# A change to a kernel

A Trainium2 kernel in Tile for eight cores. Each change is traced through the code before it is run; then its result is given, and at the end why.

## The inputs

From the reference program:

~~~python
D_MODEL = 1024
BATCH = 1
SEQ = 512
DEPTH = 1
SB_HEADS = 8
SB_HEAD_DIM = 64
SB_BLOCK = 128
DN_HEADS = 4
DN_KEY_DIM = 128
DN_VALUE_DIM = 128
DN_CONV = 4
DN_CHUNK = 64
D_FF = 2816
N_MOD = 9
EPS = 1e-6
SB_W = SB_HEADS * SB_HEAD_DIM
DN_QK_W = DN_HEADS * DN_KEY_DIM
DN_V_W = DN_HEADS * DN_VALUE_DIM
IN_SPLITS = (SB_W, SB_W, SB_W, DN_QK_W, DN_QK_W, DN_V_W, DN_V_W, DN_HEADS, DN_HEADS, D_MODEL, D_MODEL)
IN_WIDTH = 3 * SB_W + 2 * DN_QK_W + 2 * DN_V_W + 2 * DN_HEADS + 2 * D_MODEL
kernel_name = "hybrid_stickbreak_gdn_macaron_adaln"
_drawn_inputs = setup_float32
def setup_float32(seed: int = 0) -> dict:
    key = jax.random.key(0)
    ks = jax.random.split(key, 24)
    nrm = lambda k, shape, fan_in: jax.random.normal(k, shape, jnp.float32) * (fan_in ** -0.5)
    gain = lambda k, shape: 1.0 + 0.02 * jax.random.normal(k, shape, jnp.float32)
    dt = jnp.exp(jax.random.uniform(ks[14], (DEPTH, DN_HEADS), jnp.float32, np.log(1e-3), np.log(1e-1)))
    return {
        "x": jax.random.normal(ks[0], (BATCH, SEQ, D_MODEL), jnp.float32),
        "c": jax.random.normal(ks[1], (BATCH, D_MODEL), jnp.float32),
        "w_ada": nrm(ks[2], (DEPTH, D_MODEL, N_MOD * D_MODEL), D_MODEL),
        "b_ada": 0.02 * jax.random.normal(ks[3], (DEPTH, N_MOD * D_MODEL), jnp.float32),
        "g_ffn1": gain(ks[4], (DEPTH, D_MODEL)),
        "w_ffn1_in": nrm(ks[5], (DEPTH, D_MODEL, 2 * D_FF), D_MODEL),
        "w_ffn1_out": nrm(ks[6], (DEPTH, D_FF, D_MODEL), D_FF),
        "g_mix": gain(ks[7], (DEPTH, D_MODEL)),
        "w_in": nrm(ks[8], (DEPTH, D_MODEL, IN_WIDTH), D_MODEL),
        "g_q_sb": gain(ks[9], (DEPTH, SB_HEAD_DIM)),
        "g_k_sb": gain(ks[10], (DEPTH, SB_HEAD_DIM)),
        "w_conv": nrm(ks[11], (DEPTH, DN_CONV, 2 * DN_QK_W + DN_V_W), DN_CONV),
        "a_log": jnp.log(jax.random.uniform(ks[12], (DEPTH, DN_HEADS), jnp.float32, 1.0, 16.0)),
        "dt_bias": dt + jnp.log(-jnp.expm1(-dt)),
        "g_dn_out": gain(ks[13], (DEPTH, DN_VALUE_DIM)),
        "w_up_sb": nrm(ks[15], (DEPTH, SB_W, D_MODEL), SB_W),
        "w_up_dn": nrm(ks[16], (DEPTH, DN_V_W, D_MODEL), DN_V_W),
        "w_out": nrm(ks[17], (DEPTH, D_MODEL, D_MODEL), D_MODEL),
        "g_ffn2": gain(ks[18], (DEPTH, D_MODEL)),
        "w_ffn2_in": nrm(ks[19], (DEPTH, D_MODEL, 2 * D_FF), D_MODEL),
        "w_ffn2_out": nrm(ks[20], (DEPTH, D_FF, D_MODEL), D_FF),
    }
def setup_float32(seed=0):
    import zlib
    import numpy as np
    out = dict(_drawn_inputs(seed))
    spreads = {}
    factors = {'g_ffn1': 6.603,
     'g_mix': 5.443,
     'g_q_sb': 32.003,
     'g_k_sb': 32.314,
     'g_dn_out': 24.198,
     'g_ffn2': 21.437}
    for name, (base, spread) in spreads.items():
        noise = np.random.default_rng([zlib.crc32(name.encode()), seed]).standard_normal(out[name].shape)
        drawn = base * np.exp(spread * noise) if base else spread * noise
        out[name] = __import__('jax').numpy.asarray(drawn.astype(out[name].dtype))
    for name, factor in factors.items():
        out[name] = (out[name] * factor).astype(out[name].dtype)
    return out
def setup_inputs():
    return {k: jnp.asarray(v).astype(jnp.bfloat16) for k, v in setup_float32(0).items()}
~~~

## The kernel

This version passes the check below. Parts that the changes do not touch are left out, as marked.

~~~python
import numpy as np
import ml_dtypes
import concourse.bass as bass
import concourse.tile as tile
from concourse import mybir
bf = mybir.dt.bfloat16
f32 = mybir.dt.float32
AF = mybir.ActivationFunctionType
ALU = mybir.AluOpType
ACT_E = mybir.EngineType.Activation
SP_E = mybir.EngineType.SP
G8 = [list(range(8))]
EPS = 1e-6
FK = [(0, 128), (128, 128), (256, 96)]
def input_shard_spec():
    ax = ("core_a", "core_b", "hbm")
    return {
        "w_ffn1_out": (None, ax, None),
        "w_ada": (None, ax, None),
        "c": (None, ax),
    }
BANKS = dict(
    pma=[0], pmb=[4], tp=[1, 2, 3, 4], rp=[5], pB=[7], rp2=[4], hp=[4], pab=[0, 5, 6, 1], pa=[2], pb=[3],
    po=[0, 5, 6, 1, 2, 3, 0, 5], pr=[6, 1], pq=[4], pf=[2, 3, 6], wps=[5], wpt=[1],
    pba=[1], pk0=[0], pk1=[4], pk2=[5], pqk=[7], pvz=[6], pgb=[2], pgc=[1], pc=[3], pss=[1], pkk=[4],
    pD0=[1], pD1=[4], pP=[2, 0], ptk=[7], pkq=[5], ptv=[3], pqn=[3], pks=[7], prr=[5], pvt=[3],
    zp=[7, 6, 0], lp=[6, 7, 0], pY=[2, 1], pM=[4], pE=[2], pS=[1], pO=[3], pf_=[4], pys=[2],
    pus=[6, 0], pud=[4, 2], pw=[7, 3], po3=[7, 4, 0], pws=[4, 6])
def _consts():
    i = np.arange(128)
    ident = np.eye(128)
    incl = (i[:, None] <= i[None, :]) * 1.0
    ut = (i[:, None] > i[None, :]) * 1.0
    blk = ((i[:, None] // 64) == (i[None, :] // 64)) * 1.0
    sel = np.zeros((128, 128))
    sel[64 + np.arange(64), np.arange(64)] = 1.0
    nmask = np.where(i[:, None] < i[None, :], 0.0, -1e30)
    lv = []
    for b in (1, 2, 4, 8, 16, 32, 64):
        jb, ib = i[:, None] // b, i[None, :] // b
        lv.append(-1.0 * ((jb % 2 == 0) & (ib == jb + 1)))
    arr = np.concatenate([ident, incl, ut, blk, sel, nmask] + lv + [ident] * 4 + [-ident], axis=1)
    return arr.astype(ml_dtypes.bfloat16), incl.astype(np.float32)
def kernel(tc, ins, outs):
    nc = tc.nc
    V, S, P, T = nc.vector, nc.scalar, nc.gpsimd, nc.tensor
    out = outs[0]
    cb_np, cf_np = _consts()
    cb_d = nc.inline_tensor(cb_np, name="cst_b")
    cf_d = nc.inline_tensor(cf_np, name="cst_f")
    with tc.sbuf_pool(name="sb", bufs=1) as pool, tc.psum_pool(name="ps", bufs=1) as pp, \
            tc.manual_schedule(engines={ACT_E, SP_E, mybir.EngineType.PE, mybir.EngineType.DVE}):
        def st(shape, dt, name, tag=None):
            return pool.tile(shape, dt, name=name, tag=tag or name)
        uses = {}
        def ps(shape, dt, name):
            seq = BANKS[name]
            uses[name] = uses.get(name, -1) + 1
            return pp.tile(shape, dt, name=name, tag="b%d" % seq[uses[name] % len(seq)])
        def mm(o, l, r, a, z, skip=False):
            T.matmul(o, lhsT=l, rhs=r, start=a, stop=z, skip_group_check=skip)
        def keep_warm(rhs, n, name="wps"):
            wps = ps([128, 512], f32, name)
            for _ in range(n):
                mm(wps[:, 0:rhs.shape[1]], rhs[:, 0:128], rhs, True, True)
        def after(load, trig):
            tc.add_manual_dep(load.ins, trig.ins.name,
                              mybir.DependencyInfo(mybir.DependencyClass.Sync, mybir.DependencyReason.DATA),
                              reason="load yields the DMA queues to the exchange")
        D = nc.sync.dma_start
        S.preload_act_table_set("natural_log_exp_and_others")
        ccol = st([128, 1], bf, "ccol")
        D(out=ccol[:], in_=ins["c"].rearrange("o p -> p o"))
        wa = st([128, 9216], bf, "wa", "t_wa")
        D(out=wa[:, 0:2048], in_=ins["w_ada"][0][:, 0:2048])
        cb = st([128, cb_np.shape[1]], bf, "cb")
        ident = cb[:, 0:128]
        m_incl, m_ut, m_blk, m_sel, m_neg = (cb[:, 128 * k:128 * k + 128] for k in range(1, 6))
        lvm = [cb[:, 768 + 128 * k:896 + 128 * k] for k in range(7)]
        ident4 = cb[:, 768 + 896:768 + 896 + 512]
        nident = cb[:, 2176:2304]
        xt = st([128, 4, 1024], bf, "xt", "t_xt")
        xsrc = ins["x"][0].rearrange("(b p) d -> p b d", p=128)
        S.dma_start(out=cb[:, 0:128], in_=cb_d[:, 0:128])
        D(out=xt[:, 0], in_=xsrc[:, 0])
        S.dma_start(out=xt[:, 1], in_=xsrc[:, 1])
        D(out=xt[:, 2], in_=xsrc[:, 2])
        S.dma_start(out=xt[:, 3], in_=xsrc[:, 3])
        rows = st([96, 128], bf, "rows")
        rows2 = st([14, 128], bf, "rows2")
        for k, n in enumerate(("g_ffn1", "g_mix", "g_ffn2")):
            D(out=rows[8 * k:8 * k + 8], in_=ins[n][0].rearrange("(k p) -> k p", p=128))
        D(out=rows[24:96], in_=ins["b_ada"][0].rearrange("(k p) -> k p", p=128))
        pid = nc.sync.partition_id()
        h = pid // 2
        par = pid % 2
        oth = (1 - par) * 64
        w1 = st([128, 8, 2, 352], bf, "w1", "t_w")
        w1s = ins["w_ffn1_in"][0].rearrange("(k p) n -> p k n", p=128)
        w1o = st([128, 3, 1024], bf, "w1o", "t_wo")
        nhalf = st([128, 4], f32, "nhalf")
        phalf = st([128, 4], f32, "phalf")
        ones = st([128, 128], bf, "ones")
        onesf = st([128, 128], f32, "onesf")
        epst = st([128, 1], f32, "epst")
        one1 = st([128, 1], f32, "one1")
        epf = st([128, 1], f32, "epf")
        V.memset(ones[:], 1.0)
        V.memset(epst[:], EPS)
        V.memset(one1[:], 1.0)
        V.memset(onesf[:], 1.0)
        P.memset(phalf[:], 0.5)
        P.memset(epf[:], 16.0 * 128.0 * EPS * EPS)
        zeros = st([128, 512], bf, "zeros")
        P.memset(zeros[:], 0.0)
        cs = st([128, 4], f32, "cs")
        chl = st([128, 2], bf, "chl")
        S.activation(cs[:, 0:1], ccol[:], AF.Exp, scale=-1.0)
        V.tensor_scalar(cs[:, 1:2], cs[:, 0:1], 1.0, None, op0=ALU.add)
        V.reciprocal(cs[:, 2:3], cs[:, 1:2])
        V.tensor_tensor(cs[:, 3:4], cs[:, 2:3], ccol[:], op=ALU.mult)
        V.tensor_copy(chl[:, 0:1], cs[:, 3:4])
        V.tensor_tensor(chl[:, 1:2], cs[:, 3:4], chl[:, 0:1], op=ALU.subtract)
        def ada(b0, b1, name):
            nb = b1 - b0
            pm = ps([128, nb, 2], f32, "pm" + name)
            for b in range(nb):
                mm(pm[:, b], wa[:, 128 * (b0 + b):128 * (b0 + b) + 128], chl[:], True, True)
            mine = st([128, nb], f32, "mm" + name)
            V.tensor_reduce(mine[:], pm[:], axis=mybir.AxisListType.X, op=ALU.add)
            every = st([128, 8, nb], f32, "me" + name)
            with tc.collective(replica_groups=G8, shared_outs=[every[:]], sems=1) as cc:
                inc = cc.remote_dma_broadcast_einops(every[:], mine[:], remote_sem=cc.sems[0],
                                                     repeat="R p f -> S p R f")
                cc.wait_inc(cc.sems[0], inc, acquire=[every[:]])
                trig = cc.last_trigger
            return every, trig
        def ada_sum(every, nb, name):
            red = st([128, nb], f32, "mr" + name)
            V.tensor_reduce(red[:], every[:].rearrange("p r b -> p b r"), axis=mybir.AxisListType.X, op=ALU.add)
            return red
        ev0, trig_a = ada(0, 16, "a")
        for q in range(4):
            for ab in (0, 1):
                dl = D(out=w1[:, 2 * q:2 * q + 2, ab],
                       in_=w1s[:, 2 * q:2 * q + 2, bass.ds(pid * 352 + 2816 * ab, 352)])
                if q == 0 and ab == 0:
                    after(dl, trig_a)
        D(out=w1o[:, 0:2], in_=ins["w_ffn1_out"][0][0:256].rearrange("(k p) n -> p k n", p=128))
        D(out=w1o[0:96, 2], in_=ins["w_ffn1_out"][0][256:352])
        D(out=wa[:, 2048:9216], in_=ins["w_ada"][0][:, 2048:9216])
        D(out=cb[:, 128:], in_=cb_d[:, 128:])
# ... lines 153 to 172 left out
        wqk = st([128, 8, 128], bf, "wqk")
        wr = st([128, 8, 2, 128], bf, "wr")
        D(out=wba[:, :, 0:1], in_=wsrc[:, :, bass.ds(h + 3584, 1)])
        D(out=wba[:, :, 1:2], in_=wsrc[:, :, bass.ds(h + 3588, 1)])
# ... lines 177 to 183 left out
        def sqv(b, o, n, col):
            V.scalar_tensor_tensor(junk[:, 1, o:o + n], xt[:, b, o:o + n], 1.0, xt[:, b, o:o + n],
                                   op0=ALU.mult, op1=ALU.mult, accum_out=ss[:, col:col + 1])
        def gains(red, b0, jsh, jsc, gofs, name):
            g = st([128, 8], f32, "g" + name)
            t = st([128, 16], f32, "gt_" + name)
            V.tensor_tensor(t[:, 0:8], red[:, 8 * jsc - b0:8 * jsc - b0 + 8], vecs[:, 24 + 8 * jsc:32 + 8 * jsc], op=ALU.add)
            V.scalar_tensor_tensor(g[:], t[:, 0:8], 1.0, vecs[:, gofs:gofs + 8], op0=ALU.add, op1=ALU.mult)
            V.tensor_tensor(t[:, 8:16], red[:, 8 * jsh - b0:8 * jsh - b0 + 8], vecs[:, 24 + 8 * jsh:32 + 8 * jsh], op=ALU.add)
            return g, t[:, 8:16]
        S.activation(junk[:, 0], xt[:, 0], AF.Square, accum_out=ss[:, 0:1])
# ... lines 195 to 197 left out
        sqv(2, 512, 512, 4)
        V.tensor_tensor(ss[:, 2:3], ss[:, 2:3], ss[:, 4:5], op=ALU.add)
        rp = ps([128, 128], bf, "rp")
        tps = []
# ... lines 202 to 216 left out
        def scale_x(k):
            if k % 2:
                S.activation(u1[:, k], tps[k // 2][:, k % 2], AF.Copy, scale=g1[:, k:k + 1])
            else:
                V.tensor_scalar(u1[:, k], tps[k // 2][:, k % 2], g1[:, k:k + 1], None, op0=ALU.mult)
        def split(v, name):
            t = st([128, 8, 2], bf, name)
            V.tensor_copy(t[:, :, 0], v)
            V.tensor_tensor(t[:, :, 1], v, t[:, :, 0], op=ALU.subtract)
            return t
        def shift_mm(w, sh, name):
            o = st([128, 3, 2], f32, name)
            pws = ps([128, 3, 2, 2], f32, "pws")
            for m, (c, wd) in enumerate(FK):
                for ab in (0, 1):
                    for k in range(8):
                        mm(pws[0:wd, m, ab], w[:, k, ab, c:c + wd], sh[:, k], k == 0, k == 7, True)
            V.tensor_reduce(o[:, 0:2], pws[:, 0:2], axis=mybir.AxisListType.X, op=ALU.add)
            V.tensor_reduce(o[0:96, 2], pws[0:96, 2], axis=mybir.AxisListType.X, op=ALU.add)
            return o
        for k in range(4):
            scale_x(k)
        rxh = st([128, 2, 4], bf, "rxh")
        V.tensor_copy(rxh[:, 0], rx[:])
        V.tensor_tensor(rxh[:, 1], rx[:], rxh[:, 0], op=ALU.subtract)
        dgx = st([128, 2, 4, 128], bf, "dgx", "t_ggb")
        for i in (0, 1):
# ... lines 244 to 249 left out
        def rb1():
            pB = ps([128, 512], f32, "pB")
            for i in (0, 1):
                mm(pB[:], ones[:], dgx[:, i].rearrange("p b t -> p (b t)"), i == 0, i == 1)
            S.copy(rB[:, 0:256], pB[:, 0:256])
            V.tensor_copy(rB[:, 256:512], pB[:, 256:512])
            S.preload_act_table_set("silu_and_others")
        def ffn(uk, win, wout, name, mid=None, late=None, gate=None):
            hid = st([128, 3, 512], bf, "hid" + name, "t_hid")
            sil = st([128, 3, 512], f32, "sil" + name, "t_sil")
            def act(m, w, pa, pb):
                t = st([128, 2, 512], f32, "tg%d" % m, "t_part%d" % (m % 2))
                V.tensor_tensor(t[0:w, 0], pa[0:w], rB[0:w], op=ALU.mult)
                S.activation(sil[0:w, m], t[0:w, 0], AF.Silu, bias=ws1[0:w, m, 0:1])
                V.tensor_tensor(t[0:w, 1], pb[0:w], rB[0:w], op=ALU.mult)
                V.scalar_tensor_tensor(hid[0:w, m], t[0:w, 1], ws1[0:w, m, 1:2], sil[0:w, m],
                                       op0=ALU.add, op1=ALU.mult)
            acc = [ps([128, 512], f32, "pab") for _ in range(4)]
            for k in range(8):
# ... lines 269 to 314 left out
        def bcn(ap, n=4):
            return ap.unsqueeze(2).to_broadcast([128, n, 64])
        def rsum(i, recvs, gate, hprev, hn):
            pr = ps([128, 4, 64], f32, "pr")
            for r in range(8):
                mm(pr[:], ident, recvs[i][:, r], r == 0, r == 7)
            if gate is None:
                V.tensor_tensor(hn[:, 4 * i:4 * i + 4], pr[:], hprev[:, 4 * i:4 * i + 4], op=ALU.add)
                return
            t = st([128, 4, 64], f32, "rt" + hn.name, "t_rt%d" % i)
            V.tensor_tensor(t[:], pr[:], bcn(gate[:, 4 * i:4 * i + 4]), op=ALU.mult)
            V.tensor_tensor(hn[:, 4 * i:4 * i + 4], t[:], hprev[:, 4 * i:4 * i + 4], op=ALU.add)
        def norm_gather(hn, g, s, name, produce):
            sq = st([128, 8, 64], bf, "sq" + name, "t_sq")
# ... lines 329 to 343 left out
            for i in (0, 1):
                sl = slice(4 * i, 4 * i + 4)
                V.tensor_tensor(hg[:, sl], hg[:, sl], rb[:].unsqueeze(1).to_broadcast([128, 4, 64]), op=ALU.mult)
                V.tensor_tensor(un[i][:], hg[:, sl], bcn(s[:, sl]), op=ALU.add)
            keep_warm(un[1][:].rearrange("p n t -> p (n t)"), 8)
            trig = None
            with tc.collective(replica_groups=G8, shared_outs=[ug[0][:], ug[1][:]], sems=2) as cc:
                for i in (0, 1):
# ... lines 352 to 355 left out
                    trig = cc.last_trigger
            return (lambda k: ug[k // 4][:, :, k % 4]), ug, trig
        h0 = st([128, 8, 64], f32, "h0")
        md = {}
        def gate_half(j):
            g = st([128, 8], f32, "gt%d" % j)
            V.tensor_tensor(g[:], md["r1"][:, 8 * j - 16:8 * j - 8], vecs[:, 24 + 8 * j:32 + 8 * j], op=ALU.add)
            V.tensor_scalar(g[:], g[:], 0.5, None, op0=ALU.mult)
            return g
        def late1():
            md["r1"] = ada_sum(md["ev"], 56, "b")
            md["gt1"] = gate_half(2)
            md["2"] = gains(md["r1"], 16, 3, 4, 8, "2")
        def mid1():
            md["ev"] = ada(16, 72, "b")[0]
        rc1, trg1 = ffn(lambda k: u1[:, k], w1, w1o, "1", mid=mid1, late=late1)
        dl = D(out=wkq[:, :, 2, 0:64], in_=wsrc[:, :, bass.ds(h * 128 + oth + 2560, 64)])
        after(dl, trg1[0])
# ... lines 374 to 380 left out
        T.transpose(rp2[:, 0:14], rows2[0:14, :], ident[0:14, 0:14])
        S.copy(vecs[:, 96:110], rp2[:, 0:14])
        hp = ps([128, 8, 64], bf, "hp")
        for k in range(8):
            T.transpose(hp[:, k], xo[:, 128 * k:128 * k + 128], ident[0:64, 0:64])
        S.copy(h0[:], hp[:])
        dg = st([128, 12, 128], bf, "dg")
        for k in range(12):
# ... lines 389 to 397 left out
        def prod1(i):
            rsum(i, rc1, md["gt1"], h0, h1)
            if i == 0:
                keep_warm(rc1[0][:].rearrange("p r n t -> p (r n t)")[:, 0:512], 3)
# ... lines 402 to 413 left out
        s3h = split(md["3"][1], "s3h")
        dl = D(out=wr[:, :, 0], in_=wsrc[:, :, bass.ds(pid * 128 + 3592, 128)])
        after(dl, trg2)
        D(out=wr[:, :, 1], in_=wsrc[:, :, bass.ds(pid * 128 + 4616, 128)])
        wup = st([128, 8, 1024], bf, "wup", "t_wa")
        D(out=wup[0:64], in_=ins["w_up_sb"][0].rearrange("(r p) n -> p r n", p=64))
# ... lines 420 to 425 left out
        w2o = {}
        def w2_load(name, tag, m, a, b):
            t = st([128, b - a, 1024], bf, name, tag)
            o, w = FK[m]
            for r in range(a, b):
                w2o[m, r] = t[0:w, r - a]
            return D(out=t[0:w], in_=w2os[o:o + w, a:b])
        for ab in (0, 1):
            D(out=w2[:, :, ab], in_=w2s[:, :, bass.ds(pid * 352 + 2816 * ab, 352)])
        def p3(t):
            return t.rearrange("p (r t) -> p r t", r=8)
        def c4(t):
            return t.rearrange("p (c t) -> p c t", c=4)
        def bc(a):
            return a.unsqueeze(2).to_broadcast([128, 4, 128])
        def stream(p, w):
            for k in range(8):
                mm(p3(p[:]), w[:, k], u2(k), k == 0, k == 7)
                yield
        def draw(it, n):
            for _ in range(n):
                next(it, None)
# ... lines 448 to 454 left out
        def ba_half(half):
            for tb in range(4):
                for q in (0, 1):
                    for k in range(4 * half, 4 * half + 4):
                        mm(pba[64 * q:64 * q + 64, tb], ug2[half][:, 2 * tb + q, k % 4], wba[:, k], False, k == 7, True)
        mm(pba[:].rearrange("p a b -> p (a b)"), zeros[:, 0:128], zeros[:, 0:8], True, False, True)
        ba_half(0)
        draw(sk, 4)
        draw(sq_, 4)
        ba_half(1)
        draw(sk, 4)
        draw(sq_, 4)
        aa = st([128, 4], f32, "aa")
        ab_ = st([128, 4], f32, "ab_")
        beta = st([128, 4], f32, "beta")
        gg = st([128, 4], f32, "gg")
        ggb = st([128, 4, 128], f32, "ggb", "t_ggb")
        V.tensor_scalar(aa[:], pba[:, :, 1], nea[:, 1:2], None, op0=ALU.add)
        S.activation(ab_[:], aa[:], AF.Abs)
        S.activation(ab_[:], ab_[:], AF.Exp, scale=-1.0)
# ... lines 475 to 477 left out
        V.tensor_copy(pads[0][:, 3:515], pkqv[0][:])
        V.scalar_tensor_tensor(gg[:], aa[:], 0.0, ab_[:], op0=ALU.max, op1=ALU.add)
        V.tensor_scalar(gg[:], gg[:], nea[:, 0:1], None, op0=ALU.mult)
        V.tensor_copy(ggb[:], bc(gg[:]))
        V.tensor_scalar(beta[:], beta[:], 1.0, None, op0=ALU.add)
        V.reciprocal(beta[:], beta[:])
        gc = st([128, 4], f32, "gc")
# ... lines 485 to 487 left out
        E_ = c4(mx[:, 0:512])
        ETS = c4(mx[:, 512:1024])
        LT = c4(mx[:, 1024:1536])
        AT = c4(mx[:, 1536:2048])
        RH = mx[:, 2048:3072].rearrange("p (c a t) -> p c a t", c=4, a=2)
        Y = mx[:, 3072:4096].rearrange("p (c a t) -> p c a t", c=4, a=2)
        egB = st([128, 4, 128], bf, "egB")
        egl = st([128, 4], f32, "egl")
        def conv_mm(i):
            pc = ps([128, 512], f32, "pc")
            def go():
                for j in range(4):
                    mm(pc[:], dg[:, 4 * i + j], pads[i][:, j:j + 512], j == 0, j == 3)
                    yield
            return pc, go()
        def conv_post(i, pc):
            th_ = st([128, 512], f32, "thc%d" % i, "t_thc%d" % (i % 2))
            S.activation(th_[:], pc[:], AF.Tanh, scale=0.5)
            return lambda: V.scalar_tensor_tensor(kqv[:, i], th_[:], 1.0, pc[:], op0=ALU.add, op1=ALU.mult)
        pc0, cv0 = conv_mm(0)
        draw(cv0, 4)
        pgc = ps([128, 4], f32, "pgc")
        mm(pgc[:], cf[:], gg[:], True, True)
        pgb = ps([128, 4, 128], f32, "pgb")
        for c in range(4):
            mm(pgb[:, c], ggb[:, c], cf[:], True, True)
        draw(sv, 4)
        S.copy(pads[1][:, 3:515], pkqv[1][:])
        conv_post(0, pc0)()
        V.tensor_tensor(kqs[:, 0], kqv[:, 0], kqv[:, 0], op=ALU.mult)
        V.tensor_copy(gc[:], pgc[:])
        for c in range(4):
            V.tensor_scalar(da[:, c], pgb[:, c], gc[:, c:c + 1], 0.0, op0=ALU.subtract, op1=ALU.min)
        S.activation(E_, da[:], AF.Exp)
        S.activation(egc[:], gc[:], AF.Exp)
# ... lines 523 to 529 left out
        for c in range(4):
            mm(pss[:, c:c + 1], kqs[:, 0, 128 * c:128 * c + 128], ones[:, 0:1], True, True)
        draw(svz, 5)
        sse = st([128, 4], f32, "sse")
        V.tensor_scalar(sse[:], pss[:], 4.0 * EPS, None, op0=ALU.add)
        Sj = st([128, 4], f32, "Sj")
        V.reciprocal(Sj[:], sse[:])
        V.tensor_tensor(Sj[:], Sj[:], beta[:], op=ALU.mult)
        V.tensor_tensor(ETS, E_, m_incl.unsqueeze(1).to_broadcast([128, 4, 128]), op=ALU.mult)
# ... lines 539 to 551 left out
        pc1, cv1 = conv_mm(1)
        draw(cv1, 4)
        sttq = conv_post(1, pc1)
        ptk = ps([128, 4, 128], bf, "ptk")
        for c in range(4):
            T.transpose(ptk[:, c], kqv[:, 0, 128 * c:128 * c + 128], ident)
        Kd = st([128, 4, 128], bf, "Kd")
        def rhk(c):
            S.activation(RH[:, c, 1], ptk[:, c], AF.Copy, scale=egc[:, c:c + 1])
            S.activation(Kd[:, c], ptk[:, c], AF.Copy, scale=kdf[:, c:c + 1])
        rhk(0)
        draw(sv, 2)
        pD = []
        Dsb = []
# ... lines 566 to 570 left out
            for c in (0, 1):
                mm(pD[g][:, 0, c], Nl[:, 0, 2 * g + c], ident, False, False, True)
                mm(pD[g][:, 1, c], ident, Nl[:, 0, 2 * g + c], False, False, True)
            dsb = st([128, 2, 2, 128], bf, "Dsb%d" % g)
            Dsb.append(dsb)
        V.tensor_copy(Dsb[0][:], pD[0][:])
        S.copy(Dsb[1][:], pD[1][:])
        draw(sv, 2)
        S.copy(pads[2][:, 3:515], pkqv[2][:])
        def halves(ap, l, e):
            return ap.rearrange("p (j e b) -> p j e b", e=2, b=1 << l)[:, :, e]
        def halves2(ap, l, e):
            return ap.rearrange("p c (j e b) -> p c j e b", e=2, b=1 << l)[:, :, :, e]
        pPg = [ps([128, 2, 64], f32, "pP") for _ in (0, 1)]
        def lv_p(g, l):
            for c in (0, 1):
                mm(pPg[g][:, c].rearrange("p (j b) -> p j b", b=1 << l), Nl[:, l, 2 * g + c],
                   halves(Dsb[g][:, 0, c], l, 0), True, True, True)
        def lv_z(g, l):
            V.tensor_copy(halves2(Pz[:, l - 1, 2 * g:2 * g + 2], l, 0),
                          pPg[g][:].rearrange("p c (j b) -> p c j b", b=1 << l))
        def lv_u(g, l):
            pz = Pz[:, l - 1, 2 * g:2 * g + 2]
            for c in (0, 1):
                if l < 6:
                    mm(halves(pD[g][:, 0, c], l, 0), Dsb[g][:, 1, c], halves(pz[:, c], l, 0), False, False, True)
                mm(halves(pD[g][:, 1, c], l, 1), pz[:, c], halves(Dsb[g][:, 1, c], l, 1), False, l == 6, True)
        def lv_c(g, l):
            for a in ((0, 1) if l < 6 else (1,)):
                V.tensor_copy(halves2(Dsb[g][:, a], l, a), halves2(pD[g][:, a], l, a))
        def level(l, fills=()):
            f = list(fills) + [None] * 4
            def fill(i):
                if f[i] is not None:
                    f[i]()
            lv_z(0, l)
            fill(0)
            lv_u(0, l)
            if l > 1:
                lv_c(1, l - 1)
            fill(1)
            lv_p(1, l)
            lv_c(0, l)
            fill(2)
            if l < 6:
                lv_p(0, l + 1)
            lv_z(1, l)
            fill(3)
            lv_u(1, l)
            if l == 6:
                lv_c(1, 6)
        def D_(*its):
            def go():
                for it, n in its:
                    draw(it, n)
            return go
        lv_p(0, 1)
        level(1, [D_((svz, 1)), D_((svz, 2)), sttq])
        for c in range(1, 4):
            rhk(c)
        pqk = ps([128, 512], f32, "pqk")
        sqk = stream(pqk, wqk)
        gz = st([128, 512], f32, "gz")
        S.preload_act_table_set("silu_and_others")
        S.activation(gz[64:128], pvz[64:128], AF.Silu)
        pc2, cv2 = conv_mm(2)
        level(2, [D_((cv2, 1)), D_((cv2, 2)), D_((cv2, 1), (sqk, 1)), D_((sqk, 2))])
        S.activation(kqv[:, 2], pc2[:], AF.Silu)
        S.preload_act_table_set("natural_log_exp_and_others")
        QgT = st([128, 512], bf, "QgT")
        P.tensor_tensor(QgT[:], kqv[:, 1], egB[:].rearrange("p c t -> p (c t)"), op=ALU.mult)
        w2_load("w2o2", "wkq", 1, 0, 3)
        level(3, [D_((sqk, 2)), D_((sqk, 2)), D_((sqk, 1))])
        qks = st([128, 512], bf, "qks")
        S.activation(qks[:], pqk[:], AF.Square)
        vT = st([64, 512], bf, "vT")
        S.copy(vT[:], pvz[0:64])
        pkq = ps([128, 4, 128], f32, "pkq")
        def kq_mm():
            for c in range(4):
                mm(pkq[:, c], kqv[:, 0, 128 * c:128 * c + 128], kqv[:, 1, 128 * c:128 * c + 128], True, True)
        def at():
            for c in range(4):
                S.activation(AT[:, c], pkq[:, c], AF.Copy, scale=Sj[:, c:c + 1])
            P.tensor_tensor(AT, AT, ETS, op=ALU.mult)
        pqn = ps([128, 512], f32, "pqn")
        rqk = st([128, 512], f32, "rqk", "t_ggb")
        def qn_mm():
            mm(pqn[:], m_blk, qks[:], True, True)
            S.activation(rqk[:], pqn[:], AF.Ln, scale=1.0 / 64, bias=epst[:])
            S.activation(rqk[:], rqk[:], AF.Exp, scale=-0.5)
        tv = {}
        def tv_mm():
            ptv = tv["p"] = ps([128, 4, 128], bf, "ptv")
            for c in range(4):
                T.transpose(ptv[:, c], kqv[:, 2, 128 * c:128 * c + 128], ident)
        level(4, [kq_mm, qn_mm, at, tv_mm])
        for c in range(4):
            S.activation(RH[:, c, 0], tv["p"][:, c], AF.Copy, scale=nk[:, c:c + 1])
        prr = ps([128, 512], f32, "prr")
        sr0 = stream(prr, wr[:, :, 0])
        qkn = st([128, 512], bf, "qkn")
        pks = ps([64, 512], f32, "pks")
        kn = st([64, 512], bf, "kn")
        def ks_mm():
            mm(pks[:], m_sel[:, 0:64], qkn[:], True, True)
            S.copy(kn[:], pks[:])
        banks = [[(3, 0), (1, 128)], [(2, 0)], [(0, 0)]]
        sbt = {}
        sbn = {}
        sbl = {}
        def sb_scores(bi):
            w = sum(512 - 128 * b for b, _ in banks[bi])
            zp = ps([128, w], f32, "zp")
            for b, o in banks[bi]:
                wb = 512 - 128 * b
                mm(zp[:, o:o + wb], kn[:, 128 * b:128 * b + 128], qkn[0:64, 128 * b:512], True, False, True)
                mm(zp[:, o:o + 128], ident, m_neg, False, True, True)
            ls = st([128, w], f32, "ls%d" % bi, "t_ls%d" % bi)
            rp_ = st([128, w], f32, "rp%d" % bi, "t_rp%d" % bi)
            sp_ = st([128, w], bf, "sp%d" % bi)
            nl_ = st([128, w], bf, "nl%d" % bi)
            S.activation(ls[:], zp[:], AF.Abs)
            S.activation(ls[:], ls[:], AF.Exp, scale=-1.0)
            S.activation(ls[:], ls[:], AF.Ln, bias=one1[:])
            S.activation(rp_[:], zp[:], AF.Relu)
            if bi < 2:
                P.tensor_tensor(sp_[:], rp_[:], ls[:], op=ALU.add)
            wt_ = st([128, w], bf, "wT%d" % bi)
            for b, o in banks[bi]:
                sbt[b] = (sp_, nl_, wt_, o)
            sbn[bi] = (sp_, nl_, zp, ls, rp_, wt_)
        def sb_nl(bi):
            sp_, nl_, zp, ls, rp_, _ = sbn[bi]
            if bi == 2:
                V.tensor_tensor(sp_[:], rp_[:], ls[:], op=ALU.add)
            V.scalar_tensor_tensor(nl_[:], zp[:], 0.0, ls[:], op0=ALU.min, op1=ALU.subtract)
        def sb_weights_mm(bi):
            w = sum(512 - 128 * b for b, _ in banks[bi])
            lp = ps([128, w], f32, "lp")
            for b, o in banks[bi]:
                wb = 512 - 128 * b
                sp_, nl_, wt_, _ = sbt[b]
                mm(lp[:, o:o + wb], nident, nl_[:, o:o + wb], True, False, True)
                mm(lp[:, o:o + wb], m_ut, sp_[:, o:o + wb], False, b == 3, True)
                for b2 in range(b + 1, 4):
                    s2_, _, _, o2 = sbt[b2]
                    mm(lp[:, o + 128 * (b2 - b):o + wb], ones[:], s2_[:, o2:o2 + 512 - 128 * b2], False, b2 == 3, True)
            sbl[bi] = lp
        def sb_weights_exp(bi):
            S.activation(sbn[bi][5][:], sbl[bi][:], AF.Exp, scale=-1.0)
        level(5, [D_((sr0, 1)),
                  lambda: (draw(sr0, 1), V.scalar_tensor_tensor(qkn[:], pqk[:], gqk[:, 0:1], rqk[:], op0=ALU.mult, op1=ALU.mult)),
                  lambda: (draw(sr0, 1), ks_mm()), D_((sr0, 1))])
        S.activation(kqs[:, 1], kqv[:, 1], AF.Square, scale=float(np.sqrt(4.0 * 16384.0 * EPS)))
        sb_scores(0)
        level(6, [D_((sr0, 1)), D_((sr0, 1)), None, D_((sr0, 1))])
        w2_load("w2o0", "t_u1", 0, 0, 4)
        sb_scores(1)
        draw(sr0, 1)
        rs = st([128, 8, 2, 64], bf, "rs", "t_recv1")
        pYs = []
        for g in (0, 1):
            pY = ps([128, 2, 2, 128], f32, "pY")
            for c in (0, 1):
                mm(pY[:, c].rearrange("p a d -> p (a d)"), Dsb[g][:, 1, c],
                   RH[:, 2 * g + c].rearrange("p a d -> p (a d)"), True, True)
            pYs.append(pY)
        draw(sr0, 8)
        S.copy(rs[:, :, 0], p3(prr[:]))
        sb_scores(2)
        prr = ps([128, 512], f32, "prr")
        sr1 = stream(prr, wr[:, :, 1])
        pM = ps([128, 2, 128], f32, "pM")
        MT = st([128, 2, 128], bf, "MT")
        Sts = [None]
        def y_copy(g, a):
            V.tensor_copy(Y[:, 2 * g:2 * g + 2, a], pYs[g][:, :, a])
        def mt(c):
            mm(pM[:, c - 1], Y[:, c, 1], Kd[:, c], True, True)
            V.scalar_tensor_tensor(MT[:, c - 1], ident, egl[:, c:c + 1], pM[:, c - 1], op0=ALU.mult, op1=ALU.subtract)
        def state(c):
            pS = ps([128, 128], f32, "pS")
            mm(pS[:], Kd[:, c], Y[:, c, 0], True, c == 0)
            if c:
                mm(pS[:], MT[:, c - 1], Sts[c][:], False, True)
            stt = st([128, 128], bf, "St%d" % (c + 1))
            V.tensor_copy(stt[:], pS[:])
            Sts.append(stt)
        y_copy(0, 1)
        y_copy(0, 0)
        y_copy(1, 1)
        y_copy(1, 0)
        mt(1)
        state(0)
        mt(2)
        pE = ps([128, 3, 128], f32, "pE")
        for c in range(3):
            mm(pE[:, c], Y[:, c + 1, 1], AT[:, c + 1], True, True)
        pvt = ps([128, 4, 64], bf, "pvt")
        for c in range(4):
            T.transpose(pvt[:, c], vT[:, 128 * c:128 * c + 128], ident[0:64, 0:64])
        draw(sr1, 2)
        state(1)
        draw(sr1, 2)
        QeT = st([128, 3, 128], bf, "QeT")
        V.tensor_tensor(QeT[:], QgT[:, 128:512].rearrange("p (c t) -> p c t", c=3), pE[:], op=ALU.subtract)
        vsb = st([128, 4, 64], bf, "vsb")
        V.tensor_copy(vsb[:], pvt[:])
        sb_nl(0)
        state(2)
        sb_nl(1)
        draw(sr1, 2)
        draw(sr1, 8)
        w2_load("w2o3", "wr", 1, 3, 5)
        S.copy(rs[:, :, 1], p3(prr[:]))
        pO = ps([128, 4, 128], f32, "pO")
        for c in range(4):
            mm(pO[:, c], Y[:, c, 0], AT[:, c], True, c == 0)
            if c:
                mm(pO[:, c], Sts[c][:], QeT[:, c - 1], False, True)
        pOf = pO[:].rearrange("p c t -> p (c t)")
        sb_weights_mm(1)
        sb_nl(2)
        sqo = st([128, 512], bf, "sqo")
        S.activation(sqo[:], pOf, AF.Square)
        V.scalar_tensor_tensor(gz[64:128], gz[64:128], gdn[64:128], pOf[64:128], op0=ALU.mult, op1=ALU.mult)
        sb_weights_exp(1)
        pf_ = ps([128, 512], f32, "pf_")
        mm(pf_[:], ones[:], kqs[:, 1], True, False)
        mm(pf_[:], ones[:], sqo[:], False, True)
        ff = st([128, 512], f32, "ff", "t_ff")
        S.activation(ff[64:128], pf_[64:128], AF.Ln, scale=1.0 / 128, bias=epf[64:128])
        S.activation(ff[64:128], ff[64:128], AF.Exp, scale=-0.5)
        sb_weights_mm(0)
        sb_weights_exp(0)
        sb_weights_mm(2)
        sb_weights_exp(2)
        yT = st([128, 512], bf, "yT")
        pys = ps([64, 512], f32, "pys")
        mm(pys[:], zeros[:, 0:64], zeros[:], True, False, True)
        for b in (2, 3, 1, 0):
            wb = 512 - 128 * b
            _, _, wt_, o = sbt[b]
            mm(pys[:, 128 * b:512], vsb[:, b], wt_[:, o:o + wb], False, b == 0, True)
        V.tensor_tensor(yT[64:128], gz[64:128], ff[64:128], op=ALU.mult)
        V.tensor_copy(yT[0:64, 0:256], pys[:, 0:256])
        S.copy(yT[0:64, 256:512], pys[:, 256:512])
        S.preload_act_table_set("silu_and_others")
        keep_warm(QgT[:], 3, "wpt")
        rrv = st([128, 8, 2, 64], bf, "rrv", "t_recv0")
        yr = st([128, 8, 64], bf, "yr")
        with tc.collective(replica_groups=G8, shared_outs=[rrv[:], yr[:]], sems=2) as cc:
            inc = cc.remote_dma_broadcast_einops(
                rrv[:].rearrange("p r n t -> p r (n t)"), rs[:].rearrange("p r n t -> p r (n t)"),
                remote_sem=cc.sems[0], rearrange="R p S f -> S p R f")
            cc.wait_inc(cc.sems[0], inc, acquire=[rrv[:]])
            inc = cc.remote_dma_broadcast_einops(
                yr[:], yT[:].rearrange("p (s t) -> p s t", s=8),
                remote_sem=cc.sems[1], rearrange="R p S f -> S p R f")
            cc.wait_inc(cc.sems[1], inc, acquire=[yr[:]])
            trig_y = cc.last_trigger
        after(w2_load("w2o1", "t_xt", 0, 4, 8), trig_y)
        pw = [ps([128, 4, 64], f32, "pw") for _ in (0, 1)]
        for p in pw:
            mm(p[:].rearrange("p n t -> p (n t)"), zeros[:, 0:128], zeros[:, 0:256], True, False, True)
        keep_warm(yT[:], 3, "wpt")
        th = st([128, 8, 2, 64], f32, "th", "t_sil")
        S.activation(th[:], rrv[:], AF.Tanh, scale=0.5)
        S.preload_act_table_set("natural_log_exp_and_others")
        m1 = st([128, 8, 64], f32, "m1", "t_part0")
        m2 = st([128, 8, 64], f32, "m2", "t_part1")
        mg = st([128, 8, 64], bf, "mg")
        for i in (0, 1):
            sl = slice(4 * i, 4 * i + 4)
            pus = ps([128, 4, 64], f32, "pus")
            pud = ps([128, 4, 64], f32, "pud")
            for n in range(4 * i, 4 * i + 4):
                for r in range(8):
                    mm(pus[:, n - 4 * i], wup[0:64, r, 128 * n:128 * n + 128], yr[0:64, r], r == 0, r == 7, True)
                    mm(pud[:, n - 4 * i], wup[64:128, r, 128 * n:128 * n + 128], yr[64:128, r], r == 0, r == 7, True)
            V.scalar_tensor_tensor(m1[:, sl], th[:, sl, 0], 1.0, pus[:], op0=ALU.add, op1=ALU.mult)
            V.scalar_tensor_tensor(m2[:, sl], th[:, sl, 1], 1.0, pud[:], op0=ALU.add, op1=ALU.mult)
            V.tensor_tensor(mg[:, sl], m1[:, sl], m2[:, sl], op=ALU.add)
        for i in (0, 1):
            for n in range(8):
                for k in range(4 * i, 4 * i + 4):
                    mm(pw[n // 4][:, n % 4], wo[:, k, 128 * n:128 * n + 128], mg[:, k], False, k == 7, True)
        h2 = st([128, 8, 64], f32, "h2")
        h2t = st([128, 8, 64], f32, "h2t", "da")
        g3 = md["3"][0]
        hb = [st([128, 4, 64], bf, "hb%d" % i, "t_un%d" % i) for i in (0, 1)]
        ug = [st([128, 8, 4, 64], bf, "ugu%d" % i, "t_ug%d" % i) for i in (0, 1)]
        sq3 = st([128, 8, 64], bf, "sq3", "t_sq")
        rbg = st([128, 8, 64], f32, "rbg", "t_hg")
        rb3 = st([128, 64], f32, "rb3", "t_rb")
        pq = ps([128, 64], f32, "pq")
        for i in (0, 1):
            sl = slice(4 * i, 4 * i + 4)
            V.tensor_tensor(h2t[:, sl], pw[i][:], bcn(gt2[:, sl]), op=ALU.mult)
            V.tensor_tensor(h2[:, sl], h2t[:, sl], h1[:, sl], op=ALU.add)
            V.tensor_tensor(hb[i][:], h2[:, sl], bcn(g3[:, sl]), op=ALU.mult)
            S.activation(sq3[:, sl], h2[:, sl], AF.Square)
        wsb = shift_mm(w2, s3h, "wsb")
        keep_warm(mg[:].rearrange("p n t -> p (n t)"), 3)
        for k in range(8):
            mm(pq[:], ones[:], sq3[:, k], k == 0, k == 7)
        S.activation(rb3[:], pq[:], AF.Ln, scale=1.0 / 1024, bias=epst[:])
        S.activation(rb3[:], rb3[:], AF.Exp, scale=-0.5)
        S.preload_act_table_set("silu_and_others")
        keep_warm(sq3[:].rearrange("p n t -> p (n t)"), 3)
        with tc.collective(replica_groups=G8, shared_outs=[ug[0][:], ug[1][:], rbg[:]], sems=3) as cc:
            for i in (0, 1):
                inc = cc.remote_dma_broadcast_einops(
                    ug[i][:].rearrange("p r n t -> p r (n t)"), hb[i][:].rearrange("p n t -> p (n t)"),
                    remote_sem=cc.sems[i], repeat="R p f -> S p R f")
                cc.wait_inc(cc.sems[i], inc, acquire=[ug[i][:]])
            inc = cc.remote_dma_broadcast_einops(rbg[:], rb3[:], remote_sem=cc.sems[2], repeat="R p f -> S p R f")
            cc.wait_inc(cc.sems[2], inc, acquire=[rbg[:]])
            trig_u = cc.last_trigger
        def u3(k):
            return ug[k // 4][:, :, k % 4]
        after(w2_load("w2o4", "t_wa", 1, 5, 8), trig_u)
        w2_load("w2o5", "t_wout", 2, 0, 8)
        hid = st([128, 3, 512], bf, "hid3", "t_hid")
        hr = st([128, 3, 8, 64], bf, "hr3", "t_wo")
        sil = st([128, 3, 512], f32, "sil3", "t_sil")
        def act2(m, w, pa, pb):
            t = st([128, 2, 512], f32, "tf%d" % m, "t_part%d" % (m % 2))
            rb_ = rbg[0:w].rearrange("p r t -> p (r t)")
            V.tensor_tensor(t[0:w, 0], pa[0:w], rb_, op=ALU.mult)
            S.activation(sil[0:w, m], t[0:w, 0], AF.Silu, bias=wsb[0:w, m, 0:1])
            V.tensor_tensor(t[0:w, 1], pb[0:w], rb_, op=ALU.mult)
            V.scalar_tensor_tensor(hid[0:w, m], t[0:w, 1], wsb[0:w, m, 1:2], sil[0:w, m], op0=ALU.add, op1=ALU.mult)
        def fin(acc, m, w, ks):
            for k in ks:
                for ab in (0, 1):
                    mm(acc[ab][0:w], w2[:, k, ab, 128 * m:128 * m + w], u3(k), k == 0, k == 7)
        acc = [[ps([128, 512], f32, "pab") for _ in (0, 1)] for _ in (0, 1)]
        for m in (0, 1):
            fin(acc[m], m, 128, range(4))
        for m in (0, 1):
            fin(acc[m], m, 128, range(4, 8))
            act2(m, 128, *acc[m])
        acc.append([ps([128, 512], f32, "pa"), ps([128, 512], f32, "pb")])
        fin(acc[2], 2, 96, range(8))
        act2(2, 96, *acc[2])
# ... lines 918 to 934 left out
        def out_mm(i, a, b, ms):
            p = po3[i]
            for m in ms:
                w = FK[m][1]
                for r in range(8):
                    for n in range(a, b):
                        mm(p[:, n - a], w2o[m, r][:, 128 * n:128 * n + 128], hr[0:w, m, r],
                           False, m == 2 and r == 7, True)
        def finish(i, a, b):
            V.tensor_tensor(h3t[:, a:b], po3[i][:], gt3[:, a:b].unsqueeze(2).to_broadcast([128, b - a, 64]), op=ALU.mult)
            V.tensor_tensor(h3[:, a:b], h3t[:, a:b], h2[:, a:b], op=ALU.add)
        def turn(i, a, b):
            pf = ps([64, b - a, 128], bf, "pf")
            for n in range(a, b):
                T.transpose(pf[:, n - a], h3[:, n], ident)
            S.copy(fos[i][:], pf[:].rearrange("p n d -> p (n d)"))
        out_mm(0, *pieces[0], (0, 1))
        out_mm(1, *pieces[1], (0, 1))
# ... lines 953 to 971 left out
~~~

## The check

Each version is built for the chip and then run in the instruction-level simulator with its race detector on. The run must end, and the outputs must be finite and agree with the reference within bounds. A version can fail by a data race, a semaphore race, a deadlock, NaN or inf, wrong values, a read of memory that it has not written, or a refusal by the build. The simulator fills memory that was never written with NaN and refuses most reads of bytes that still belong to an earlier tile. Tile gives a tile its slot at its first write; tiles of one tag take their slots in the order in which the code first writes them, while other ready work may be reordered; a deadlock over slots is found when the kernel is built.

## Change 1, to the kernel above

~~~diff
--- before.py
+++ after.py
@@ -23,8 +23,8 @@
     pma=[0], pmb=[4], tp=[1, 2, 3, 4], rp=[5], pB=[7], rp2=[4], hp=[4], pab=[0, 5, 6, 1], pa=[2], pb=[3],
     po=[0, 5, 6, 1, 2, 3, 0, 5], pr=[6, 1], pq=[4], pf=[2, 3, 6], wps=[5], wpt=[1],
     pba=[1], pk0=[0], pk1=[4], pk2=[5], pqk=[7], pvz=[6], pgb=[2], pgc=[1], pc=[3], pss=[1], pkk=[4],
-    pD0=[1], pD1=[4], pP=[2, 0], ptk=[7], pkq=[5], ptv=[3], pqn=[3], pks=[7], prr=[5], pvt=[3],
-    zp=[7, 6, 0], lp=[6, 7, 0], pY=[2, 1], pM=[4], pE=[2], pS=[1], pO=[3], pf_=[4], pys=[2],
+    pD0=[1], pD1=[4], pP=[2, 0], ptk=[7], pkq=[5], ptv=[3], pqn=[3], pks=[7], prr=[6], pvt=[3],
+    zp=[7, 5, 0], lp=[5, 7, 0], pY=[2, 1], pM=[4], pE=[2], pS=[3], pO=[3], pf_=[4], pys=[2],
     pus=[6, 0], pud=[4, 2], pw=[7, 3], po3=[7, 4, 0], pws=[4, 6])
 def _consts():
     i = np.arange(128)
@@ -693,8 +693,8 @@
             S.activation(ls[:], zp[:], AF.Abs)
             S.activation(ls[:], ls[:], AF.Exp, scale=-1.0)
             S.activation(ls[:], ls[:], AF.Ln, bias=one1[:])
-            S.activation(rp_[:], zp[:], AF.Relu)
             if bi < 2:
+                S.activation(rp_[:], zp[:], AF.Relu)
                 P.tensor_tensor(sp_[:], rp_[:], ls[:], op=ALU.add)
             wt_ = st([128, w], bf, "wT%d" % bi)
             for b, o in banks[bi]:
@@ -703,7 +703,7 @@
         def sb_nl(bi):
             sp_, nl_, zp, ls, rp_, _ = sbn[bi]
             if bi == 2:
-                V.tensor_tensor(sp_[:], rp_[:], ls[:], op=ALU.add)
+                V.scalar_tensor_tensor(sp_[:], zp[:], 0.0, ls[:], op0=ALU.max, op1=ALU.add)
             V.scalar_tensor_tensor(nl_[:], zp[:], 0.0, ls[:], op0=ALU.min, op1=ALU.subtract)
         def sb_weights_mm(bi):
             w = sum(512 - 128 * b for b, _ in banks[bi])
@@ -723,11 +723,9 @@
                   lambda: (draw(sr0, 1), V.scalar_tensor_tensor(qkn[:], pqk[:], gqk[:, 0:1], rqk[:], op0=ALU.mult, op1=ALU.mult)),
                   lambda: (draw(sr0, 1), ks_mm()), D_((sr0, 1))])
         S.activation(kqs[:, 1], kqv[:, 1], AF.Square, scale=float(np.sqrt(4.0 * 16384.0 * EPS)))
-        sb_scores(0)
-        level(6, [D_((sr0, 1)), D_((sr0, 1)), None, D_((sr0, 1))])
+        level(6, [D_((sr0, 1)), lambda: sb_scores(0), D_((sr0, 1)), D_((sr0, 1))])
         w2_load("w2o0", "t_u1", 0, 0, 4)
         sb_scores(1)
-        draw(sr0, 1)
         rs = st([128, 8, 2, 64], bf, "rs", "t_recv1")
         pYs = []
         for g in (0, 1):
@@ -759,36 +757,35 @@
             Sts.append(stt)
         y_copy(0, 1)
         y_copy(0, 0)
-        y_copy(1, 1)
-        y_copy(1, 0)
         mt(1)
         state(0)
+        y_copy(1, 1)
+        state(1)
+        y_copy(1, 0)
         mt(2)
         pE = ps([128, 3, 128], f32, "pE")
         for c in range(3):
             mm(pE[:, c], Y[:, c + 1, 1], AT[:, c + 1], True, True)
+        QeT = st([128, 3, 128], bf, "QeT")
+        V.tensor_tensor(QeT[:], QgT[:, 128:512].rearrange("p (c t) -> p c t", c=3), pE[:], op=ALU.subtract)
+        draw(sr1, 2)
+        state(2)
         pvt = ps([128, 4, 64], bf, "pvt")
         for c in range(4):
             T.transpose(pvt[:, c], vT[:, 128 * c:128 * c + 128], ident[0:64, 0:64])
-        draw(sr1, 2)
-        state(1)
-        draw(sr1, 2)
-        QeT = st([128, 3, 128], bf, "QeT")
-        V.tensor_tensor(QeT[:], QgT[:, 128:512].rearrange("p (c t) -> p c t", c=3), pE[:], op=ALU.subtract)
         vsb = st([128, 4, 64], bf, "vsb")
         V.tensor_copy(vsb[:], pvt[:])
         sb_nl(0)
-        state(2)
         sb_nl(1)
         draw(sr1, 2)
-        draw(sr1, 8)
-        w2_load("w2o3", "wr", 1, 3, 5)
-        S.copy(rs[:, :, 1], p3(prr[:]))
         pO = ps([128, 4, 128], f32, "pO")
         for c in range(4):
             mm(pO[:, c], Y[:, c, 0], AT[:, c], True, c == 0)
             if c:
                 mm(pO[:, c], Sts[c][:], QeT[:, c - 1], False, True)
+        draw(sr1, 8)
+        S.copy(rs[:, :, 1], p3(prr[:]))
+        w2_load("w2o3", "wr", 1, 3, 5)
         pOf = pO[:].rearrange("p c t -> p (c t)")
         sb_weights_mm(1)
         sb_nl(2)
~~~

### Trace

1. Hunks in order.
 - BANKS: prr 5→6; zp [7,6,0]→[7,5,0]; lp [6,7,0]→[5,7,0]; pS 1→3.
 - sb_scores: the Relu into rp_ runs only for bi<2.
 - sb_nl(2): sp_ comes from zp in PSUM instead of rp_.
 - sb_scores(0) moves into fill 1 of level 6; one draw(sr0, 1) after sb_scores(1) goes.
 - The state section: y_copy(1,*) is interleaved with mt(1), state(0), state(1); QeT, state(2) and pvt are reordered; one draw(sr1, 2) goes; pO now precedes the last sr1 draws, the rs copy and the load of w2o3 (tag "wr").

2. Bank 6 first. The tile before prr is pvz. Its readers are `S.activation(gz[64:128], pvz[64:128], AF.Silu)` after level 1 and `S.copy(vT[:], pvz[0:64])` after level 3. prr is first written by level 5's fill 0, so pvz is drained earlier in ACT's order. svz is drawn 5, 1 and 2, which is 8, so no later matmul is printed for pvz. The second prr takes the same bank after `S.copy(rs[:, :, 0], p3(prr[:]))`. Next comes pus (bank 6), after the second rs copy. Closed.

3. Is sr0 still complete before that copy? Draws: four in level 5, then fills 0, 2 and 3 of level 6 make seven. The removed draw was the eighth, but `draw(sr0, 8)` before the copy gives k=7 with stop; further next calls return None. sr1: 2, 2, then 8, so all eight before `S.copy(rs[:, :, 1], p3(prr[:]))`. Both sums end.

4. Bank 5: pk2 was copied to pads[2] before the levels; pkq is read in `at()` in level 4 by ACT. zp of bi=1 is written after level 6, so pkq is free. The first lp call is sb_weights_mm(1), which gets bank 5, where zp1 sits. zp1's last reader is `V.scalar_tensor_tensor(nl_[:], zp[:], ...)` in sb_nl(1), placed before sb_weights_mm(1). The first lp matmul reads that nl_ anyway. No cycle.

5. Bank 7: pks, then zp0, then the second lp (bi=0), then pw[0]. pks is read by `S.copy(kn[:], pks[:])` in level 5. zp0 is last read in sb_nl(0), ahead of sb_weights_mm(0). lp is read by sb_weights_exp(0) before pw. Bank 0: pPg[1] is last read by lv_z(1, 6); zp2 follows; sb_nl(2) is in code before sb_weights_mm(2). Closed.

6. sb_scores(0) in level 6: does it have its inputs? kn and qkn come from level 5 fills 2 and 1. Fill 1 comes after lv_u(0,6) and lv_c(1,5); zp lies in bank 7 while pD0 is in bank 1 and pD1 in bank 4, so a start there clears no bits of theirs: the Trainium skill's PSUM page limits the clearing to the written bank. ACT runs Abs, Exp, Ln, Relu, with natural_log_exp_and_others preloaded after level 2 and no other preload printed between. PE's wait is on the kn copy, which ACT issues earlier and which depends only on earlier PE work. No loop.

7. The new operand: `V.scalar_tensor_tensor(sp_[:], zp[:], 0.0, ls[:], op0=ALU.max, op1=ALU.add)`. One input is PSUM, the other SBUF, the output bf16 in SBUF. The PSUM page allows VectorE at most one PSUM tensor input; this has one. max(z,0)+ls equals the former relu(z)+ls. For bi=2 rp_ is neither written nor read: sb_nl no longer touches it, and the other users of sbn take index 5, which is wt_. A tile with no access claims no slot at a first write and reads no NaN.

8. The state chain by hand. y_copy(0,·) fills Y for c=0,1. mt(1) needs Y[:,1,1] and Kd[:,1]; state(0) needs Y[:,0,0]; state(1) needs Y[:,1,0], MT[:,0] and Sts[1], all produced. mt(2) needs Y[:,2,1], from y_copy(1,1). state(2) needs Y[:,2,0] from y_copy(1,0), MT[:,1], Sts[2]. The list grows None, St1, St2, St3 as indexed. pE reads Y[:,1..3,1], all written by then.

9. Does pS in bank 3 block? Before it ptv, whose readers are the four RH[:, c, 0] activations after level 4; the pY matmuls need RH and come earlier still. DVE order: Y copies of g=0, MT0, St1, Y(1,1), St2, Y(1,0), MT1, QeT, St3, vsb. PE order: pM0, pS0, pS1, pM1, pE, two sr1, pS2, pvt. pS1 waits for the St1 copy, which needs only pS0; pM1 waits for Y(1,1) before it and for MT0's read of the same bank. pS2 waits for St2. pvt waits for St3, which DVE reaches after QeT, and QeT needs pE, issued before pS2. pO waits for vsb. Every wait points backward.
 Had pS stayed in bank 1, state(0) would precede the last pY1 read; bank 3 removes this. pY1 is then followed in bank 1 by wpt, after y_copy(1,0).

10. Bank 2: pY0, read by y_copy(0,·), then pE, read by QeT, then pys. Bank 4: pD1 is drained by lv_c(1,6) at the end of level 6, then pM, then pf_ after both MT reads. Bank 3 after pS has pvt, pO, then pw[1]; pO's readers sqo and gz come first.

11. Accumulation: pO's groups are opened and closed one column block at a time, while the partly drawn sr1 group sits in bank 6. Between state(1) and state(2) the sr1 group stays open over matmuls in banks 2, 3 and 4 only. No foreign start hits it. keep_warm's wps in bank 5 comes after lp0 was read by sb_weights_exp(1).

12. w2o3 on tag "wr": its SP write comes after all sr1 matmuls in the code, and the last sr1 matmul depends on nothing from SP after it. `S.copy(rs[:, :, 1], ...)` precedes the collective that sends rs. sqo on ACT now follows the rs copy, which waits on PE work issued before lp. No cycle.

13. Weighing: no fault was found. The riskiest new access is pS taking bank 3 between ptv and pvt; the V.tensor_copy into stt and the ptv activations before it close it. Next is lp over zp1 in bank 5, closed by sb_nl(1) standing first. Lines 539 to 551 and 566 to 570 are left out; they come before the moved parts. The forecast is a pass.

Verdict before the run: it passes the check (chance of passing: 89 in 100).

### Result

The version passed the check.

## Why change 1 passed

A near version deadlocked:

~~~text
concourse.bass_interp.DeadlockException: Deadlock detected!
Tile pS_1149 (needed by I-1150, InstMatmult from kernel.py::61) is waiting for a slot of tag 'b1' of pool 'ps' (bufs=1); all of that tag's slots are held by pY_1126.
Tile w2o3_1199 (needed by I-1200, InstDMACopy from kernel.py::432) is waiting for a slot of tag 'wr' of pool 'sb' (bufs=1); all of that tag's slots are held by wr_203.
If the tiles on a line above must be live at the same time, raise bufs= for their tag or give some of them another tag.
Core 0, ins I-1152, InstTensorCopy from kernel.py::756 deadlocked waiting for instruction I-1150, InstMatmult from kernel.py::61 to complete in instruction I-1152
[cut]
~~~

From that version to this one:

~~~diff
--- before.py
+++ after.py
@@ -25,5 +25,5 @@
     pba=[1], pk0=[0], pk1=[4], pk2=[5], pqk=[7], pvz=[6], pgb=[2], pgc=[1], pc=[3], pss=[1], pkk=[4],
     pD0=[1], pD1=[4], pP=[2, 0], ptk=[7], pkq=[5], ptv=[3], pqn=[3], pks=[7], prr=[6], pvt=[3],
-    zp=[7, 5, 0], lp=[5, 7, 0], pY=[2, 1], pM=[4], pE=[2], pS=[1], pO=[3], pf_=[4], pys=[2],
+    zp=[7, 5, 0], lp=[5, 7, 0], pY=[2, 1], pM=[4], pE=[2], pS=[3], pO=[3], pf_=[4], pys=[2],
     pus=[6, 0], pud=[4, 2], pw=[7, 3], po3=[7, 4, 0], pws=[4, 6])
 def _consts():
@@ -787,5 +787,4 @@
         S.copy(rs[:, :, 1], p3(prr[:]))
         w2_load("w2o3", "wr", 1, 3, 5)
-        sb_weights_mm(1)
         pOf = pO[:].rearrange("p c t -> p (c t)")
         sb_weights_mm(1)
~~~

The easiest break is the reordering that puts state(0) before both g=1 copies of Y, and state(1) between those two copies. state(0) first writes a new pS tile while pYs[1], in bank 1 (`pY=[2, 1]`), has yet to be read by y_copy(1, 1) and y_copy(1, 0). VectorE is in the `manual_schedule` engine set, so its order is the code's: `V.tensor_copy(stt[:], pS[:])` of state(0) stands before both of those copies.

`pS=[3]` keeps this right. Bank 3 holds ptv, whose readers are the four `RH[:, c, 0]` activations that precede the pY matmuls, so pS0 waits for nothing that comes later.

The near version had `pS=[1]`. Its message says pS_1149, needed by matmult I-1150, waits for tag b1, held by pY_1126, and that the copy I-1152 waits for I-1150. That copy matches state(0)'s stt copy; the copies that release pY stand behind it on VectorE, so the ring closes. The w2o3 wait on wr_203 is likely downstream, since the remaining `wr` reads by sr1 stand behind the stuck matmul on TensorE. The near version also called `sb_weights_mm(1)` twice; the extra call stands after the load of w2o3, so behind the stuck matmul, and the printed part of the message does not name it. The rule is slot release against fixed engine order, from the message and the code. Tile found it while building, so nothing reached a chip.

The trace in hindsight. The forecast was right. Step 9 decided it: it listed the VectorE and TensorE orders and stated that with bank 1 "state(0) would precede the last pY1 read; bank 3 removes this", which the near run bears out.

Step 11 is false in one place: "Between state(1) and state(2) the sr1 group stays open over matmuls in banks 2, 3 and 4 only." sr1's first draw comes after pE, so pM1 (bank 4) and pE (bank 2) precede it. While the group is open the other matmuls are pS2, pvt and pO, all in bank 3. The conclusion stands.

The other counts recompute: sr0 4+3 then 1, sr1 2+2 then 4, svz 5+1+2. Steps 2 and 4 partly rest on left-out lines for pvz and pk2. The pass settles the slot order of banks 1 and 3.

To carry over. When a change moves a producer ahead of the reads of a tile on a hand-ordered engine, check for each bank whether the tile now written first needs a slot whose last reader stands later on that same engine. Here moving pS to a bank already drained removes the ring.
